# A change to a kernel

A Trainium2 kernel in Tile. Each change is traced through the code before it is run; then its result is given, and at the end why.

## The inputs

From the reference program:

~~~python
D_MODEL = 1024
BATCH = 1
SEQ = 512
DEPTH = 2
GRID_W = 64
CTX_LEN = 256
N_MIXERS = 2
N_ATTN_LAYERS = (DEPTH + N_MIXERS - 1) // N_MIXERS
N_RET_LAYERS = DEPTH // N_MIXERS
HEAD_DIM = 64
N_HEADS = D_MODEL // HEAD_DIM
N_KV_HEADS = N_HEADS // 4
GQA_GROUP = N_HEADS // N_KV_HEADS
WINDOW = 128
ATTN_BLOCK = 128
ATTN_PROJ = (N_HEADS + 2 * N_KV_HEADS) * HEAD_DIM
RET_HEADS = D_MODEL // 256
RET_QK_DIM = D_MODEL // RET_HEADS
RET_V_DIM = 2 * D_MODEL // RET_HEADS
RET_VWIDTH = 2 * D_MODEL
RET_CHUNK = 128
RET_PROJ = 2 * D_MODEL + 2 * RET_VWIDTH
D_FF = -(-8 * D_MODEL // (3 * 256)) * 256
ROPE_BASE = 10000.0
EPS = 1e-6
NEG_INF = -1e30
kernel_name = 'hybrid_swa_sink_retention_dit'
_drawn_inputs = setup_inputs
def setup_inputs(seed: int = 0) -> dict:
    key = jax.random.key(seed)
    ks = jax.random.split(key, 19)
    f32 = jnp.float32
    def nrm(k, shape, scale):
        return jax.random.normal(k, shape, f32) * scale
    gamma = 1.0 - 2.0 ** (-5.0 - np.arange(RET_HEADS))
    decay_init = jnp.asarray(np.log(gamma / (1.0 - gamma)), dtype=f32)
    return {
        'x': nrm(ks[0], (BATCH, SEQ, D_MODEL), 1.0),
        'c': nrm(ks[1], (BATCH, D_MODEL), 1.0),
        'ctx': nrm(ks[2], (BATCH, CTX_LEN, D_MODEL), 1.0),
        'c_ctx': nrm(ks[3], (D_MODEL,), 1.0),
        'ada_w': nrm(ks[4], (DEPTH, D_MODEL, 6 * D_MODEL), 0.5 * D_MODEL ** -0.5),
        'ada_b': nrm(ks[5], (DEPTH, 6 * D_MODEL), 0.02),
        'norm1_g': 1.0 + nrm(ks[6], (DEPTH, D_MODEL), 0.02),
        'norm2_g': 1.0 + nrm(ks[7], (DEPTH, D_MODEL), 0.02),
        'ffn_w_in': nrm(ks[8], (DEPTH, D_MODEL, 2 * D_FF), D_MODEL ** -0.5),
        'ffn_w_out': nrm(ks[9], (DEPTH, D_FF, D_MODEL), D_FF ** -0.5),
        'attn_w_qkv': nrm(ks[10], (N_ATTN_LAYERS, D_MODEL, ATTN_PROJ), D_MODEL ** -0.5),
        'attn_q_norm': 1.0 + nrm(ks[11], (N_ATTN_LAYERS, HEAD_DIM), 0.02),
        'attn_k_norm': 1.0 + nrm(ks[12], (N_ATTN_LAYERS, HEAD_DIM), 0.02),
        'attn_sink': nrm(ks[13], (N_ATTN_LAYERS, N_HEADS), 0.5),
        'attn_w_o': nrm(ks[14], (N_ATTN_LAYERS, N_HEADS * HEAD_DIM, D_MODEL), (N_HEADS * HEAD_DIM) ** -0.5),
        'ret_w_qkvg': nrm(ks[15], (N_RET_LAYERS, D_MODEL, RET_PROJ), D_MODEL ** -0.5),
        'ret_decay_logit': decay_init[None, None, :] + nrm(ks[16], (N_RET_LAYERS, 2, RET_HEADS), 0.01),
        'ret_gn_g': 1.0 + nrm(ks[17], (N_RET_LAYERS, RET_VWIDTH), 0.02),
        'ret_w_o': nrm(ks[18], (N_RET_LAYERS, RET_VWIDTH, D_MODEL), RET_VWIDTH ** -0.5),
    }
def setup_inputs(seed=0):
    import zlib
    import numpy as np
    out = dict(_drawn_inputs(seed))
    spreads = {}
    factors = {'norm1_g': 7.681,
     'norm2_g': 6.412,
     'attn_q_norm': 8.0,
     'attn_k_norm': 8.0,
     'attn_sink': 8.0,
     'ret_gn_g': 8.0}
    for name, (base, spread) in spreads.items():
        noise = np.random.default_rng([zlib.crc32(name.encode()), seed]).standard_normal(out[name].shape)
        drawn = base * np.exp(spread * noise) if base else spread * noise
        out[name] = jnp.asarray(drawn.astype(out[name].dtype))
    for name, factor in factors.items():
        out[name] = (out[name] * factor).astype(out[name].dtype)
    return out
~~~

## The kernel

This version passes the check below. Parts that the changes do not touch are left out, as marked.

~~~python
import math
from contextlib import ExitStack
import concourse.bass as bass
import concourse.tile as tile
from concourse import mybir
from concourse._compat import with_exitstack
F32 = mybir.dt.float32
F32R = mybir.dt.float32r
BF16 = mybir.dt.bfloat16
AF = mybir.ActivationFunctionType
ALU = mybir.AluOpType
P = 128
D = 1024
KT = D // P
# ... lines 15 to 42 left out
def dit_kernel(ctx, tc, xT, cT, crow, small, consts, masks, tabs0, tabs1, jtab, adaQ, adaN, adaT, wst, out):
    nc = tc.nc
    mult, add, sub = ALU.mult, ALU.add, ALU.subtract
# ... lines 46 to 50 left out
    rp = ctx.enter_context(tc.tile_pool(name="rp", bufs=1, reuse_waits="tile"))
    psJ = ctx.enter_context(tc.tile_pool(name="psJ", bufs=1, reuse_waits="tile", space=PSUM))
    def T(pool, cols, tag, bufs, dt=F32):
        return pool.tile([P, cols], dt, tag=tag, bufs=bufs, name=tag)
    def pj(n=512):
# ... lines 56 to 75 left out
    def after(ins, others):
        for o in others:
            tc.add_manual_dep(ins.ins, o.ins.name, order, reason="table set turn")
# ... lines 79 to 83 left out
        ins = nc.scalar.activation(*args, **kw)
# ... lines 85 to 88 left out
        ins = nc.scalar.activation(out_, in_, AF.Silu)
# ... lines 90 to 96 left out
    def w_raw(pool=None, bufs=2):
        raw = T(pool or rp, 1024, "wraw", bufs)
        nc.sync.dma_start(raw, wst[wpos[0]])
        wpos[0] += 1
        return raw
    def w_parts(pool, own=2):
        bufs = own
# ... lines 104 to 109 left out
    def next_w(pool, own=2, raw=None, behind=(), low=()):
        raw = raw or w_raw()
        hi, lo = w_parts(pool, own)
        after(nc.scalar.copy(hi, raw), behind)
        after(nc.vector.tensor_tensor(lo, raw, hi, op=sub), low)
        return hi, lo
    def mm3(o, w, x, first, last, behind=()):
        whi, wlo = w
        xhi, xlo = x
        after(nc.tensor.matmul(o, whi, xhi, start=first, stop=False), behind)
# ... lines 120 to 125 left out
        for k in range(KT):
            for w, o in zip(ws, os):
                ins = mm3(o, (w[0][:, k * P:(k + 1) * P], w[1][:, k * P:(k + 1) * P]), hs[k], k == 0, k == KT - 1)
            if k == at and between:
                between([ins])
    def split(t, hi, lo):
        nc.scalar.copy(hi, t)
        return nc.vector.tensor_tensor(lo, t, hi, op=sub)
    def load_stream(s, first=0, end=KT):
        res = []
        if s == 0:
            for k in range(KT):
                t = T(rp, 512, "res", 12)
                nc.sync.dma_start(t, xT[:, k, :])
                res.append(t)
        else:
            for k in range(first, end, 2):
                t = T(rp, 512, "res", 12)
                nc.sync.dma_start(t.rearrange("p (a n) -> p a n", a=2), cT[:, k:k + 2, :])
                res += [t[:, 0:SC], t[:, SC:2 * SC]]
        return res
    def t_sq(n):
        return T(rp, 512, "sq", 2)[:, :n]
    def t_hn(n):
        return T(rp, 512, "hn", 2)[:, :n]
    def t_y(s):
        return T(rp, NTOK[s], f"y{s}", 1)
    def neg_half_rstd(y, z, tot, count):
        first = lnexp(y, tot, AF.Ln, scale=1.0 / count, bias=eps)
        lnexp(y, y, AF.Exp, scale=-0.5)
        square = nc.scalar.activation(z, y, AF.Square, scale=0.5 / math.sqrt(count))
        nc.vector.scalar_tensor_tensor(z, tot, count * EPS, z, add, mult)
        nc.vector.scalar_tensor_tensor(y, z, -0.75, y, add, mult)
        return first, square
    ssq = [None, None]
    def add_square(s, k, t, c=slice(None), eng=nc.vector, tmp=t_sq, fresh=True):
        if k == 0:
            if fresh:
                ssq[s] = t_y(s)
            return nc.scalar.activation(ssq[s][:, c], t[:, c], AF.Square)
        sq = tmp(NTOK[s])[:, c]
        ins = nc.scalar.activation(sq, t[:, c], AF.Square)
        eng.tensor_tensor(ssq[s][:, c], ssq[s][:, c], sq, op=add)
        return ins
    def rms(s, c=slice(None), bank=pj, behind=()):
        y = ssq[s][:, c]
        n = y.shape[1]
        tot = bank()[:, :n]
        after(nc.tensor.matmul(tot, ones, y, start=True, stop=True), behind)
        return neg_half_rstd(y, t_sq(n), tot, D)
    hpool = [None]
    def t_h(s):
        return T(hpool[0], 512, ("h", "hc")[s], (16, 8)[s], F32R)
    def off_grid(pool, cols):
        nc.gpsimd.memset(T(pool, cols, "off%d" % cols, 1), 0.0)
    def h_tiles(s):
        hi = t_h(s)
        if s == 0:
            return hi, t_h(s)
        return hi[:, 0:SC], hi[:, SC:2 * SC]
    def modulate(l, s, which, k, res, h, c=slice(None), t=None, behind=()):
        y = ssq[s][:, c]
        if t is None:
            t = t_hn(y.shape[1])
        after(nc.vector.scalar_tensor_tensor(t, res[k][:, c], acol[l, s, which][:, k:k + 1], y, mult, mult), behind)
        hi, lo = h[0][:, c], h[1][:, c]
        b = mods[l, s][:, 3 * which, k:k + 1]
        nc.scalar.activation(hi, t, AF.Identity, bias=b)
        return nc.vector.scalar_tensor_tensor(lo, t, b, hi, add, sub)
    def norm_mod(l, s, which, res):
        h = []
        for k in range(KT):
            h.append(h_tiles(s))
            last = modulate(l, s, which, k, res, h[k])
        return h, last
    def gated_add(s, l, part, d, o, res):
        return nc.vector.scalar_tensor_tensor(res[d], o, mods[l, s][:, part, d:d + 1], res[d], mult, add)
    def cond_rows(pool):
        cr = T(pool, 2048, "crow", 1)
        nc.sync.dma_start(cr, crow.broadcast_to([P, 2048]))
# ... lines 206 to 214 stand in the diff
        for s in streams:
            junk = T(rp, 1024, "y0", 1, BF16) if l else T(room, 1024, "junk", 1, BF16)
            tiled.append(nc.vector.tensor_tensor_reduce(junk, w, cr[:, s * 1024:(s + 1) * 1024], 1.0,
                                                 sm_t[:, C_ADAB + l * 48 + j:C_ADAB + l * 48 + j + 1], mult, add,
                                                        mods[l, s][:, part, d:d + 1]))
            after(tiled[-1], behind)
    A = ExitStack()
    psA = A.enter_context(tc.tile_pool(name="psA", bufs=1, reuse_waits="tile", space=PSUM))
    hpool[0] = A.enter_context(tc.tile_pool(name="hA", bufs=1, reuse_waits="tile", side="right"))
    pT = lambda: T(psA, 512, "pT", 2)
    pO = lambda: T(psA, 512, "pO", 1)
    def cond_columns(pool):
        t = T(pool, 256, "ccol", 1).rearrange("p (k c) -> p k c", c=32)
        nc.vector.memset(t, 0.0)
        silu(t[:, :, 0:2], sm_t[:, C_C:C_C + 16].rearrange("p (k s) -> p k s", s=2))
        return t
    ccol = cond_columns(hpool[0])
    ln_exp_turn()
    def unit_load(u):
        w = []
        for kk in range(4):
            w.append(T(st_p, 1024, "adan", 8))
            nc.sync.dma_start(w[kk], adaN[u, kk])
        return [t[:, a * 512:(a + 1) * 512] for t in w for a in range(2)]
    def ada_unit(u, w, bank=pT, ccol=ccol):
        part, d0 = u // 2, u % 2 * 4
        o = bank()[:, 0:P]
        for k in range(KT):
            for j in range(4):
                nc.tensor.matmul(o[32 * j:32 * j + 32, :], ccol[:, k, :], w[k][:, j * P:(j + 1) * P],
                                 start=k == 0, stop=k == KT - 1)
        rows = t_sq(P)
        nc.scalar.copy(rows, o)
        def finish():
            t = bank()[:, 0:P]
            nc.tensor.transpose(t, rows, ident)
            tv = t.rearrange("p (j c) -> p c j", c=32)
            for s in range(2):
                nc.vector.tensor_tensor(mods[0, s][:, part, d0:d0 + 4], tv[:, s, :],
                                        sm_t[:, C_ADAB + 4 * u:C_ADAB + 4 * u + 4], op=add)
        return finish
    def ada_quarter_load(q):
        w = [T(st_p, 1024, "adan", 8) for _ in range(4)]
        for i in (2, 3, 0, 1):
            nc.sync.dma_start(w[i], adaQ[q, i // 2, i % 2])
        return w
    def quarter_product(o, w, part):
        for k2 in range(4):
            for j in range(4):
                k = 2 * k2 + j // 2
                c0 = (k % 4) * 256 + j % 2 * P
                nc.tensor.matmul(o[32 * j:32 * j + 32, part * P:(part + 1) * P], ccol[:, k, :],
                                 w[2 * part + k // 4][:, c0:c0 + P], start=k2 == 0, stop=k2 == 3)
    def quarter_columns(q, t, s, parts=(0, 1)):
        tv = t.rearrange("p (f h d c) -> p c h f d", f=2, h=2, d=2)
        bias = sm_t[:, C_ADAB:C_ADAB + 16].rearrange("p (f d) -> p f d", f=2)[:, :, 2 * q:2 * q + 2]
        f = slice(parts[0], parts[-1] + 1)
        col = mods[0, s][:, f, 2 * q:2 * q + 2]
        nc.vector.tensor_tensor(col, tv[:, s, 0, f], bias[:, f], op=add)
        nc.vector.tensor_tensor(col, tv[:, s, 1, f], col, op=add)
        if 1 in parts:
            fold_gain(0, s, 0, 2 * q, 2 * q + 2)
    def ada_quarter(q, w, copy, scale_fill, shift_fill, middle=None):
        o, t = pT()[:, 0:256], pT()[:, 0:256]
        scales, shifts = (T(st_p, P, "rows", 2) for _ in range(2))
        quarter_product(o, w, 1)
        copy(scales, o[:, P:])
        scale_fill()
        nc.tensor.transpose(t[:, P:], scales, ident)
        quarter_columns(q, t, 0, (1,))
        if middle:
            middle()
        quarter_product(o, w, 0)
        nc.scalar.copy(shifts, o[:, 0:P])
        shift_fill()
        nc.tensor.transpose(t[:, 0:P], shifts, ident)
        return lambda: quarter_columns(q, t, 0, (0,)), lambda: quarter_columns(q, t, 1)
    AK = ExitStack()
    akv = AK.enter_context(tc.tile_pool(name="akv", bufs=1, reuse_waits="tile"))
    psS = ExitStack()
# ... lines 295 to 297 left out
    h, raw = [[], []], []
# ... lines 299 to 302 left out
    def raw_cols(i, c):
        return raw[i][:, c] if i < 2 else raw[i][c.start // 512][:, c.start % 512:c.start % 512 + c.stop - c.start]
# ... lines 305 to 308 left out
    def low(i, c):
# ... lines 310 to 313 left out
    raw = [T(rp, 1024, "wraw", 2) for _ in range(2)]
    raw += [key_room(), key_room()]
# ... lines 316 to 384 left out
    def values(s, q, tiles=None):
# ... lines 386 to 399 left out
    def key_room_w(raw=None, behind=()):
        if raw is None:
            raw = w_raw()
            raw = raw[:, 0:512], raw[:, 512:1024]
        hi, lo = [], []
        for c in range(2):
            hi.append(T(akv, 512, "k", 8, F32R))
            lo.append(T(akv, 512, "k", 8, F32R))
            after(nc.scalar.copy(hi[c], raw[c]), behind)
            nc.vector.tensor_tensor(lo[c], raw[c], hi[c], op=sub)
# ... lines 410 to 439 left out
    with tc.manual_schedule(engines={mybir.EngineType.PE, mybir.EngineType.DVE, mybir.EngineType.Activation}):
# ... lines 441 to 452 left out
        hidden0(0, 0, 1, between=(lambda: low(0, quarters[0]), lambda: low(1, quarters[0])), shifts=c0)
# ... lines 454 to 456 left out
        low(2, HEAD)
# ... lines 458 to 462 left out
        hidden0(0, 2, 3, between=(lambda: low(0, quarters[1]), lambda: low(1, quarters[1])), shifts=c0, at=1)
        c1()
        high(2, BACK)
        low(2, BACK)
# ... lines 467 to 469 left out
        low(0, quarters[2])
        low(1, quarters[2])
# ... lines 472 to 481 left out
        low(3, HEAD)
        keys(0, 2)
        hidden0(1, 0, 1)
        low(0, quarters[3])
        low(1, quarters[3])
# ... lines 487 to 497 left out
        low(3, BACK)
# ... lines 499 to 511 left out
    with tc.manual_schedule(engines={mybir.EngineType.PE}):
# ... lines 513 to 520 left out
        ends.pop()()
# ... lines 522 to 525 left out
        ends.pop()()
# ... lines 527 to 541 left out
    def make_q(j, w=None, raw=None, behind=()):
        w = w or cut(next_w(None, 0, raw, behind, behind))
# ... lines 544 to 657 left out
        def turn(self, kis, heads, eng, behind=()):
# ... lines 659 to 711 left out
    for piece in make_q(1, raw=q_raw[1], behind=[key_last[1]]):
# ... lines 713 to 716 left out
    streams = []
    def load_streams():
        context = load_stream(1)
        streams.extend(((0, load_stream(0)), (1, context)))
# ... lines 721 to 739 left out
    def last_room_w():
        raw, lo = w_raw(), T(akv, 1024, "rope0", 1, F32R)
        hi = [T(akv, 512, "k", 8, F32R) for _ in range(2)]
        for c in range(2):
            cs = slice(512 * c, 512 * c + 512)
            after(nc.scalar.copy(hi[c], raw[:, cs]), copied[-1:])
            nc.vector.tensor_tensor(lo[:, cs], raw[:, cs], hi[c], op=sub)
        return [(hi[k // 4][:, k % 4 * P:k % 4 * P + P], lo[:, k * P:k * P + P]) for k in range(KT)]
    def out_part(s, d, k0, k1, bank=pj):
# ... lines 749 to 754 left out
        ins = gated_add(s, 0, 2, d, begun[s, d], streams[s][1])
        add_square(s, d, streams[s][1][d])
# ... lines 757 to 764 left out
    def unit_half():
        u, c, w = halves.pop()
# ... lines 767 to 782 left out
    end = lambda: ends.pop(0)()
# ... lines 784 to 803 left out
        behind = ()
# ... lines 805 to 822 left out
    PLAIN, ADA_FROM = 2, 4
# ... lines 824 to 830 left out
    (_, xr), (_, cres) = streams
# ... lines 832 to 853 left out
    F = ExitStack()
    psF = F.enter_context(tc.tile_pool(name="psF", bufs=1, reuse_waits="tile", space=PSUM))
    Q = ExitStack()
    hq = Q.enter_context(tc.tile_pool(name="hq", bufs=1, reuse_waits="tile", side="right"))
    fp = F.enter_context(tc.tile_pool(name="fp", bufs=1, reuse_waits="tile"))
# ... lines 859 to 862 left out
    tm = [fp32[k % 4][:, k // 4 * WIDE:(k // 4 + 1) * WIDE] for k in range(KT)]
    A = {(k, 0): parts(T(ep, 768, "aq", 8, F32R)) for k in range(KT)}
    A.update({(k, 1): parts(quarter()) for k in range(KT)})
    def latent_shape(w):
        h1 = THIRDS[0]
        for k in range(KT):
            t, b, (hi, lo) = tm[k], mods[0, 0][:, 3, k:k + 1], A[k, 0]
            nc.vector.scalar_tensor_tensor(t[:, 0:SX], xr[k], acol[0, 0, 1][:, k:k + 1], ssq[0], mult, mult)
            shaped.append((nc.scalar.activation(hi, t[:, h1], AF.Identity, bias=b),
                           nc.vector.scalar_tensor_tensor(lo, t[:, h1], b, hi, add, sub)))
            if k == 0:
                w.append(next_w(fp, 1))
    shaped, context_scaled = [], []
    def context_shape(behind):
        rms(1, behind=behind)
        for k in range(KT):
            for s, c in ((0, slice(384, SX)), (1, slice(SX, WIDE))):
                t = tm[k][:, c]
                if s:
                    context_scaled.append(nc.vector.scalar_tensor_tensor(t, cres[k], acol[0, 1, 1][:, k:k + 1], ssq[1],
                                                                         mult, mult))
                after(nc.scalar.activation(t, t, AF.Identity, bias=mods[0, s][:, 3, k:k + 1]), shaped[min(k + 2, KT - 1)][:1])
            split(tm[k][:, THIRDS[1]], *A[k, 1])
    park = T(fp, 2048, "crow", 1)
    def token_sums():
        h1, h2 = THIRDS
        for k in range(4):
            t1, t2 = tm[k], tm[k + 4]
            b1, b2 = (mods[0, 0][:, 3, i:i + 1] for i in (k, k + 4))
            stt = nc.vector.scalar_tensor_tensor
            nc.vector.tensor_tensor(t2[:, h2], t1[:, h2], t2[:, h2], op=add)
            stt(t1[:, h2], t1[:, h1], b1, t1[:, h2], add, sub)
            stt(t1[:, h1], t2[:, h2], b1, t1[:, h1], sub, sub)
            stt(park[:, k * 384:(k + 1) * 384], t2[:, h1], b2, t1[:, h1], add, sub)
            for n, t in ((1, t2[:, h2]), (3, t1[:, h2]), (2, t1[:, h1])):
                hi, lo = S[n, k] = parts(quarter())
                ins = nc.scalar.copy(hi, t)
                if n == 3:
                    thirds.append(ins)
                nc.vector.tensor_tensor(lo, t, hi, op=sub)
    def last_sum():
        for k in range(4):
            S[4, k] = parts(quarter())
            split(park[:, k * 384:(k + 1) * 384], *S[4, k])
    S, thirds = {}, []
    operand = {"11": lambda k: A[k, 0], "12": lambda k: A[k + 4, 0], "22": lambda k: A[k + 4, 1],
               **{n: (lambda k, n=n: S[n, k]) for n in (1, 2, 3, 4)}}
    def new_act():
        return T(ep, 2 * WIDE, "act", 5, F32R)
    def finish_half(a, i, t, up):
        nc.vector.tensor_tensor(t, t, up, op=mult)
        c = THIRDS[i]
        rounded[0] = nc.scalar.copy(a[:, c], t)
        return nc.vector.tensor_tensor(a[:, c.start + WIDE:c.stop + WIDE], t, a[:, c], op=sub)
    def project_half(w, i, tag):
        o = bank(tag)
        project(w, [A[k, i] for k in range(KT)], o)
        return o
    def gate_half(w, i):
        t = t_hn(384)
        silu(t, project_half(w, i, "X"))
        return t
    def plain(w, ts=()):
        a = new_act()
        ts = [*ts, *(gate_half(w[0], i) for i in range(len(ts), 2))]
        for i in range(2):
            finish_half(a, i, ts[i], project_half(w[1], i, "Y"))
        return a
    def first_two(w, w1):
        a, ts = new_act(), []
        for i in range(2):
            X, Y = bank("X"), bank("Y")
            project_pair(w, [A[k, i] for k in range(KT)], (X, Y), None if i else context_shape)
            t = t_sq(384)
            silu(t, X)
            finish_half(a, i, t, Y)
            if i == 0:
                ts.append(gate_half(w1[0], 0))
                w1.append(spare_w(context_scaled[3:4], context_scaled[3:4]))
        return a, plain(w1, ts)
# ... lines 943 to 951 stand in the diff
        l_, r_ = slice(0, 512), slice(512, 1024)
        b11 = w_parts(fp, 1)
        after(nc.scalar.copy(b11[0], g), copied_up if f == PLAIN + 1 else [])
        nc.vector.tensor_tensor(b11[1], g, b11[0], op=sub)
        t1 = T(fp, 512, "bhi", 1, F32R), T(fp, 512, "blo", 1, F32R)
        nc.vector.tensor_tensor(g[:, l_], u[:, l_], g[:, l_], op=sub)
        split(g[:, l_], *t1)
        nc.vector.tensor_tensor(g[:, l_], u[:, r_], g[:, l_], op=sub)
        nc.vector.tensor_tensor(g[:, r_], g[:, r_], g[:, l_], op=sub)
        b24 = w_parts(fp, 1)
        high = nc.scalar.copy(b24[0], g)
        half = nc.vector.tensor_tensor(b24[1], g, b24[0], op=sub)
        if middle:
            for ins in thirds:
                after(ins, [high])
            middle()
        nc.vector.tensor_tensor(u[:, l_], u[:, r_], u[:, l_], op=sub)
        b3 = w_parts(fp, 1)
        third = nc.scalar.copy(b3[0], u)
        nc.vector.tensor_tensor(b3[1], u, b3[0], op=sub)
        if cr:
            ada_next(half)
        X, Y, Z = bank("X"), bank("Y"), bank("Z")
        c11, c12, c22, c21 = t_hn(384), t_hn(384), t_sq(384), t_sq(384)
        a = new_act()
        product(Y, operand["11"], b11, 0, True)
        ins = [nc.scalar.copy(c11, Y)]
        after(rounded[0], ins)
        after(third, ins)
        product(X, operand["12"], b11, 512, True)
        nc.vector.tensor_tensor(c11, c11, X, op=add)
        silu(c11, c11)
        product(Y, operand[2], b24, 0, False)
        copies[:] = [nc.scalar.copy(c12, Y)]
        product(Z, operand[1], t1, 0, True)
        copies.append(nc.scalar.copy(c21, Z))
        product(Y, operand[3], b3, 0, False)
        copied_up[:] = [nc.scalar.copy(c22, Y)]
        nc.vector.tensor_tensor(c22, c22, c21, op=add)
        product(Z, operand[4], b3, 512, False)
        nc.vector.tensor_tensor(c12, c12, Z, op=add)
        finish_half(a, 0, c12, c11)
        last_product[0] = product(Y, operand["22"], b24, 512, False)
# ... lines 995 to 1004 stand in the diff
        for c in range(2):
            hi, lo = (T(ep, 768, "aq", 8, F32R)[:, 0:512] for _ in range(2))
            src = raw[:, 512 * c:512 * c + 512]
            after(nc.scalar.copy(hi, src), copies[:1])
            nc.vector.tensor_tensor(lo, src, hi, op=sub)
            w[0].append(hi)
            w[1].append(lo)
        copies.pop(0)
        return w
    def out_products(o, wd, c0, acts, c, step, behind=(), ks=None):
        gsz = len(acts)
        for k in ks or range(gsz):
            a, b = divmod(c0 + k * step, 512)
            ws = [x[a][:, b:b + P] if isinstance(x, list) else x[:, c0 + k * step:c0 + k * step + P] for x in wd]
            mm3(o, ws, (acts[k][:, c], acts[k][:, c.start + WIDE:c.stop + WIDE]), k == 0, k == gsz - 1,
                () if k else behind)
    def output(acts):
        nd = 1024 // (len(acts) * P)
        w = []
        for d in range(KT):
            if len(w) * nd <= d:
                w.append(next_w(fp, 1, raw_turn()))
            for s, res, c in streams:
                o = bank("Z")[:, 0:SC] if s else pj()
# ... lines 1029 to 1035 stand in the diff
            added.append(nc.vector.scalar_tensor_tensor(res[d][:, part], o, mods[0, s][:, 5, d:d + 1],
                                                        res[d][:, part], mult, add))
            add_square(s, d, res[d], part, eng=nc.gpsimd if s else nc.vector, fresh=fresh)
        for s, res, c, part in ((0, xr, HALVES[0], HALVES[0]), (1, cres, slice(SX, WIDE), slice(0, SC)),
                                (0, xr, HALVES[1], HALVES[1])):
            for d in range(KT):
# ... lines 1042 to 1047 stand in the diff
                else:
                    begun.append(o)
                    out_products(o, w[0], d * P, acts, c, 2 * P, last_product, range(3))
                    if not d:
                        continue
# ... lines 1053 to 1060 stand in the diff
                    rms(0, HALVES[0], lambda: bank("X"))
                elif d == 2 and c.start and not s:
                    rms(1, bank=lambda: bank("Y"))
    def unit(u):
        w = [T(hq, 768, "aq", 20)[:, 0:512] for _ in range(KT - 4 * (u == 11))]
        if u == 11:
            more = T(fp, 2048, "crow", 1)
            w += [more[:, i * 512:(i + 1) * 512] for i in range(4)]
# ... lines 1069 to 1078 stand in the diff
    w01 = [next_w(fp, 1)]
    latent_shape(w01)
    first = first_two(w01, [next_w(fp, 1, low=shaped[-1])])
    columns = cond_columns(hq)
    ends = [unit(10), unit(11)]
    token_sums()
    f, prev = 0, None
    for gsz in FFN_GROUPS:
        acts = []
        for i in range(gsz):
            if f < PLAIN:
                acts.append(first[f])
                if f == 1:
                    ends.pop(0)()
            else:
                a, end = seven(last_sum if f == PLAIN else None)
                acts.append(a)
                if f == PLAIN:
                    ends.pop(0)()
                    cr = cond_rows(fp)
                if i or f == PLAIN + 2:
                    ada_next(end)
            if i == 0 and prev is not None:
# ... lines 1102 to 1108 stand in the diff
    wsel[0] = 2
    last_output(prev)
    F.close()
    E.close()
    for l, s, w in ((1, 0, 0), (1, 1, 0), (1, 0, 1)):
        fold_gain(l, s, w)
    wsel[0] = 0
    R = ExitStack()
    hS = H.enter_context(tc.tile_pool(name="hS", bufs=1, reuse_waits="tile", side="right"))
    psR = R.enter_context(tc.tile_pool(name="psR", bufs=1, reuse_waits="tile", space=PSUM))
    qw = R.enter_context(tc.tile_pool(name="qw", bufs=1, reuse_waits="tile"))
    qa = R.enter_context(tc.tile_pool(name="qa", bufs=1, reuse_waits="tile"))
    qp = R.enter_context(tc.tile_pool(name="qp", bufs=1, reuse_waits="tile"))
    W4 = lambda n: T(psR, 512, n, 2)
    h_sum = [(T(hS, 512, "sA", 16, F32R), T(hS, 512, "sA", 16, F32R)) for _ in range(KT)]
    h_first = [T(hpool[0], 512, "aq", 12, F32R) for _ in range(4)]
    h_rest = [(T(hpool[0], 512, "aq", 12, F32R), T(hpool[0], 512, "aq", 12, F32R)) for _ in range(4)]
    chunk_base = wpos[0]
    def chunk(i, own=False):
        raw = T(qw, 1024, "wx", 4) if own else T(rp, 1024, "wraw", 2)
        nc.sync.dma_start(raw, wst[i])
        return raw
    def split_chunk(raw, behind=(), low=()):
        hi, lo = w_parts(qp)
        after(nc.scalar.copy(hi, raw), behind)
        last_split[0] = nc.vector.tensor_tensor(lo, raw, hi, op=sub)
        after(last_split[0], low)
        return hi, lo
    last_split, hm = [None], []
    def t_qk(dt=F32R):
        return T(hpool[0], 512, "qk", 8, dt)
    def operands(first, sums):
        def of(n):
            if isinstance(n, int):
                return lambda k: [a[:, HALVES[n % 2 if n < 3 else n == 3]] for a in sums[2 * k + (n in (2, 3))]]
            return lambda k: first(4 * (n[1] == "2") + k, int(n[0]) - 1)
        return of
    def token_sums(hm, part, sh2, sums, behind=()):
        q1, q2 = HALVES
        shift = mods[1, 0][:, part]
        nc.vector.tensor_tensor(sh2[:, 0:4], shift[:, 0:4], shift[:, 4:8], op=add)
        for k in range(4):
            t1, t2 = hm[k], hm[k + 4]
            after(nc.vector.scalar_tensor_tensor(t2[:, q2], t1[:, q2], sh2[:, k:k + 1], t2[:, q2], add, add), behind)
            nc.vector.tensor_tensor(t1[:, q2], t1[:, q1], t1[:, q2], op=sub)
            nc.vector.scalar_tensor_tensor(t1[:, q1], t2[:, q2], shift[:, k:k + 1], t1[:, q1], sub, sub)
            nc.vector.scalar_tensor_tensor(t2[:, q1], t2[:, q1], shift[:, k + 4:k + 5], t1[:, q1], add, sub)
            for i, t in enumerate((t2, t1)):
                last = split(t, *sums[2 * k + i])
        return last
    def first_quarters(k, half):
        if k < 4:
            return h_first[k][:, 0:SC], h_first[k][:, SC:2 * SC]
        return [a[:, HALVES[half]] for a in h_rest[k - 4]]
    quarter_of = operands(first_quarters, h_sum)
    def latent_norm(ks, half, behind=()):
        b, y, c = mods[1, 0], ssq[0], HALVES[half]
        for k in ks:
            if not half:
                hm.append(t_qk(F32))
            t = hm[k][:, c]
            after(nc.vector.scalar_tensor_tensor(t, xr[k][:, c], acol[1, 0, 0][:, k:k + 1], y[:, c], mult, mult), behind)
            if k < 4 and half:
                continue
            hi, lo = first_quarters(k, half)
            nc.scalar.activation(hi, t, AF.Identity, bias=b[:, 0, k:k + 1])
            nc.vector.scalar_tensor_tensor(lo, t, b[:, 0, k:k + 1], hi, add, sub)
    h_ctx = []
    def context_norm():
        h, last = norm_mod(1, 1, 0, cres)
        h_ctx.extend(h)
        return last
    def context_half(i):
        return lambda k: h_ctx[4 * i + k]
    def product_q(o, a, w, first):
        for k in range(4):
            xhi, xlo = a(k)
            for e in range(2):
                ws = slice(k * 256 + e * P, k * 256 + e * P + P)
                for i, (p, r) in enumerate(((w[0], xhi), (w[1], xhi), (w[0], xlo))):
# ... lines 1189 to 1191 left out
    def product_v(os, a, w, first, tiles=(0, 1)):
# ... lines 1193 to 1213 left out
    def strips(hd, behind=(), pieces=None):
# ... lines 1215 to 1242 left out
        ins = product_v(Y, quarter_of("11"), w, True, (0,))
# ... lines 1244 to 1256 left out
    b11, Yv, vt, ins = values_first(b11)
    rms(0, HALVES[1], bank=pj, behind=[ins])
    for hd in range(RH):
# ... lines 1260 to 1347 left out
        for ins in [] if hd else late:
# ... lines 1349 to 1458 left out
        def turned(c):
            for e, (hi, lo) in enumerate(yt):
# ... lines 1461 to 1463 left out
                low = nc.vector.scalar_tensor_tensor(lo[:, c], t, gn, hi[:, c], mult, sub)
            return high, low
# ... lines 1466 to 1506 left out
        def first_weights(room, behind=(), low=()):
            raw = w_raw()
            hi, lo = room()
            ahead.append((hi, lo))
            after(nc.scalar.copy(hi, raw), behind)
            after(nc.vector.tensor_tensor(lo, raw, hi, op=sub), low)
# ... lines 1513 to 1519 left out
        def second_norm(k, c, behind=()):
# ... lines 1521 to 1542 left out
        scaled.append(rms(0, HALVES[0], behind=behind)[1])
# ... lines 1544 to 1546 left out
    F = ExitStack()
    psF = F.enter_context(tc.tile_pool(name="psF", bufs=1, reuse_waits="tile", space=PSUM))
    fa = F.enter_context(tc.tile_pool(name="fa", bufs=1, reuse_waits="tile"))
    fp = F.enter_context(tc.tile_pool(name="fp", bufs=1, reuse_waits="tile"))
    ring += [rp, rp, hW, hW, fp, fp]
    wsel[0] = 4
    sh2 = T(fp, 16, "sh2", 1)
    sA = [(T(fp, 512, "sA", 16, F32R), T(fp, 512, "sA", 16, F32R)) for _ in range(KT)]
    off_grid(fp, 48)
# ... lines 1556 to 1563 left out
        muls.append(nc.vector.tensor_tensor(t, t, uo, op=mult))
# ... lines 1565 to 1580 left out
    def seven(added, behind=()):
        g, u = w_raw(fp, 2), w_raw()
        b11 = w_parts(fp, 4)
        b22 = T(hM, 512, "hm", 8, F32R), T(hM, 512, "hm", 8, F32R)
        b14, b32 = w_parts(fp, 4), w_parts(fp, 4)
        after(nc.scalar.copy(b11[0], g), behind)
        after(nc.vector.tensor_tensor(b11[1], g, b11[0], op=sub), behind)
        split(u[:, 512:1024], *b22)
        sums = quarter_sums(g, u)
        if added:
            after(sums[0], muls[-1:])
            after(sums[1], added[:1])
        for (hi, lo), t, i in ((b14, g, 1), (b32, u, 2)):
            after(nc.scalar.copy(hi, t), finished[-1:] if added else [])
            after(nc.vector.tensor_tensor(lo, t, hi, op=sub), added[i:i + 1])
        X, Y, Z = (T(psF, 512, n, 2)[:, 0:SC] for n in "XYZ")
# ... lines 1597 to 1619 left out
    def output(acts, final):
# ... lines 1621 to 1623 left out
        for d in range(KT):
            while len(w) * nd <= d:
                w.append(next_w(fp, 4))
# ... lines 1627 to 1631 left out
            added.append(gated_add(0, 1, 5, d, o, xr))
# ... lines 1633 to 1635 left out
    f, prev, added = 0, None, []
    for gsz in FFN_GROUPS:
        acts = []
        for i in range(gsz):
            if f < 2:
                acts.append(first[f])
            elif f == 2:
                w = [next_w(fp, behind=scaled), next_w(fp, behind=done[-1:], low=done[-1:])]
                token_sums(hm, 3, sh2, sA, done[7:8])
                acts.append(plain(w))
            else:
                acts.append(seven(added if f == 3 else [], finished[-1:] + added[2:3] if f == 4 else []))
# ... lines 1648 to 1708 left out
def _tables(np):
# ... lines 1710 to 1721 left out
    cr, sr, cc, sc = _angles(np, 64)
    cos = np.concatenate([cr, cr, cc, cc], 1).T
    sin = np.concatenate([-sr, sr, -sc, sc], 1).T
    tabs0 = np.stack([np.concatenate([cos, cos]), np.concatenate([sin, sin])], 1)
    cr, sr, cc, sc = _angles(np, 256)
    tabs1 = np.stack([np.concatenate([cr, cc], 1).T, np.concatenate([sr, sc], 1).T], 1)
# ... lines 1728 to 1776 left out
~~~

## The check

Each version is built for the chip and then run in the instruction-level simulator with its race detector on. The run must end, and the outputs must be finite and agree with the reference within bounds. A version can fail by a data race, a semaphore race, a deadlock, NaN or inf, wrong values, a read of memory that it has not written, or a refusal by the build. The simulator fills memory that was never written with NaN and refuses most reads of bytes that still belong to an earlier tile. Tile gives a tile its slot at its first write; tiles of one tag take their slots in the order in which the code first writes them, while other ready work may be reordered; a deadlock over slots is found when the kernel is built. The race detector takes semaphore waits and drains, with what follows from them, as order. Queue order serves between TensorE's matmuls and transposes, except in the row-tile case below; on another engine it does not order a compute instruction's write after an earlier compute instruction's read, whatever the distance. It also counts as data races, when nothing orders them, two engines on one PSUM bank and 32-partition quadrant, reads included; two matmuls from different row tiles of one tiling mode into one bank and quadrant; and two Pool instructions in which different Q7 cores both read or both write the same 16 partitions, the cores being counted from each operand's start partition. A wait on an engine's compute instruction covers its earlier compute instructions. Most reads of SBUF or PSUM bytes last written under another tensor's name are refused, padding included.

## Change 1, to the kernel above

~~~diff
--- before.py
+++ after.py
@@ -206,9 +206,10 @@
         for i in range(2):
             silu(cr[:, i * 1024:(i + 1) * 1024], cr[:, i * 1024:(i + 1) * 1024])
         return cr
-    tiled = []
+    tiled, tile_streams = [], []
     def ada_tile(l, part, d, streams, cr, behind, room, w=None):
         j = part * 8 + d
+        tile_streams.append(streams)
         if w is None:
             w = T(room, 1024, "adaw", 1 if l else 3)
         (nc.gpsimd if l else nc.sync).dma_start(w, adaT[l, j])
@@ -943,9 +944,10 @@
     def raw_turn():
         raws[0] += 1
         return w_raw(None if raws[0] % 3 else fp, 2 if raws[0] % 3 else 1)
-    def ada_next(behind):
-        if ada_q and f >= ADA_FROM:
-            ada_tile(*ada_q.pop(0), cr, [behind], fp)
+    def ada_next(behind, both=False):
+        q = both_q if both else ada_q
+        if q and f >= ADA_FROM:
+            ada_tile(*q.pop(0), cr, [behind], fp)
     last_product, copies, rounded, copied_up = [None], [], [None], []
     def seven(middle=None):
         g, u = raw_turn(), raw_turn()
@@ -995,10 +997,12 @@
         silu(c21, Y)
         return a, finish_half(a, 1, c22, c21)
     streams = ((0, xr, slice(0, SX)), (1, cres, slice(SX, WIDE)))
+    spared = []
     def spare_w(behind=(), low=()):
         raw, w = w_raw(), (T(fp, 1024, "wraw", 1, F32R), T(fp, 1024, "adaw", 1, F32R))
         after(nc.scalar.copy(w[0], raw), behind)
-        after(nc.vector.tensor_tensor(w[1], raw, w[0], op=sub), low)
+        spared[:] = [nc.vector.tensor_tensor(w[1], raw, w[0], op=sub)]
+        after(spared[0], low)
         return w
     def token_room_w():
         raw, w = raw_turn(), ([], [])
@@ -1029,7 +1033,7 @@
                 out_products(o, w[d // nd], d % nd * P, acts, c, nd * P)
                 ins = gated_add(s, 0, 5, d, o, res)
                 if cr and s == 0 and d % 2:
-                    ada_next(ins)
+                    ada_next(ins, True)
     def last_output(acts):
         w, added, begun = [], [], []
         def sum_up(s, d, o, res, part, fresh):
@@ -1042,6 +1046,9 @@
                 if len(w) * 2 <= d:
                     w.append((token_room_w, token_room_w, lambda: next_w(fp, 1, raw_turn()),
                               lambda: spare_w(added[1:2]))[len(w)]())
+                    if len(w) == 4:
+                        for ins in last_tile:
+                            after(ins, spared)
                 o = bank("Z")[:, 0:SC] if d % 2 else pj(SC)
                 if s or c.start or d > 1:
                     out_products(o, w[d // 2], d % 2 * P, acts, c, 2 * P, last_product)
@@ -1053,8 +1060,6 @@
                     for i, p in enumerate(begun):
                         out_products(p, w[0], i * P, acts, c, 2 * P, ks=(3,))
                     sum_up(s, 0, begun[0], res, part, True)
-                    for ins in tiled[-2:]:
-                        after(ins, added)
                 sum_up(s, d, o, res, part, s == 1 or c.start == 0)
                 if s and d == 2:
                     ln_exp_turn()
@@ -1069,10 +1074,10 @@
         for k in range(KT):
             nc.sync.dma_start(w[k], adaN[u, k // 2][:, k % 2 * 512:k % 2 * 512 + 512])
         return ada_unit(u, w, pj, columns)
-    ada_q = []
+    ada_q, both_q, last_tile = [], [], []
     for i in range(2 * KT):
         ada_q += [(1, 2 + (2 * i + e) // KT, (2 * i + e) % KT, (0,)) for e in range(2)]
-        ada_q.append((1, i // KT, i % KT, (0, 1)))
+        both_q.append((1, i // KT, i % KT, (0, 1)))
     wsel[0] = 0
     raws = [0]
     cr = None
@@ -1102,7 +1107,8 @@
                 output(prev)
             f += 1
         prev = acts
-    assert not ada_q
+    last_tile += tiled[-len(tile_streams[-1]):]
+    assert not ada_q and not both_q
     Q.close()
     H = ExitStack()
     hpool[0] = H.enter_context(tc.tile_pool(name="hR", bufs=1, reuse_waits="tile", side="right"))
~~~

### Trace

1. The hunks in order.
 - Hunk 1 adds `tile_streams`, to which `ada_tile` appends the stream tuple of each tile. It touches no memory.
 - Hunk 2: `ada_next` gets `both` and pops from `both_q` or `ada_q`. The tiles still go to tag "adaw" of `fp` and tag "y0" of `rp`.
 - Hunk 3: `spare_w` records its vector subtraction in `spared`. That instruction writes `T(fp, 1024, "adaw", 1, F32R)`.
 - Hunk 4: `output` passes `True`, so its tiles come from `both_q`.
 - Hunk 5: in `last_output`, once `len(w) == 4`, each of `last_tile` is put after `spared`.
 - Hunk 6 removes `after(ins, added)` for `tiled[-2:]`.
 - Hunk 7 splits the queue: 32 one-stream entries and 16 two-stream entries.
 - Hunk 8 fills `last_tile` after the group loop and asserts that both queues are empty.

2. Queue counts: does either assertion fire? `range(2 * KT)` is 16 trips, so `ada_q` gets 32 entries and `both_q` 16. `D_FF` is 11 * 256 = 2816, which is 22 blocks of 128. `FFN_GROUPS` is not printed, but `act` has 5 slots, and while `output(prev)` runs the previous group plus one new act are alive, so groups hold at most 4. `last_output` multiplies k = 0..3, so the last group has 4. Six groups such as 2, 4, 4, 4, 4, 4 fit.

3. By hand with that grouping, starts are f = 0, 2, 6, 10, 14, 18. `if cr: ada_next(half)` pops for f = 4..21, which is 18. `ada_next(end)` pops for f >= 4 when `i` is nonzero or f is 4: 18 less the starts 6, 10, 14, 18, which is 14. The sum is 32, the length of `ada_q`. `output` at f = 2 pops nothing because `f >= ADA_FROM` fails; at 6, 10, 14 and 18 it pops at d = 1, 3, 5, 7, so 16, the length of `both_q`. If a group instead started at f = 4, the `PLAIN + 2` clause would keep 32, and a fifth output would find `both_q` empty and skip. Neither assertion is a suspect under these groupings.

4. Which instruction is `last_tile`? The final pop is at f = 21, i = 3, through `ada_next(end)`: entry i = 15, e = 1, giving part 2 + 31 // 8 = 5, d = 7, streams `(0,)`. So `tile_streams[-1]` has length 1 and `tiled[-1:]` is the single `tensor_tensor_reduce` of that tile. It reads `w` and `cr`, and writes the bf16 junk tile and `mods[1, 0][:, 5, 7:8]`. All operands are in SBUF and on the engine as before, so legality is unaltered. The entries still cover stream 0 of parts 2 to 5 and both streams of parts 0 and 1, as the old single queue did.

5. Where does that tile's `w` live? `ada_next` calls `ada_tile(*q.pop(0), cr, [behind], fp)` without `w`, so the line is `w = T(room, 1024, "adaw", 1 if l else 3)` with l = 1 and room `fp`: tag "adaw", one slot. The GpSimd DMA fills it and `tiled[-1]` reads it. That slot is released only when `tiled[-1]` has read it.

6. Removed edge: does the loss of `after(ins, added)` expose anything? The old edge ordered the last two reductions after the first gated add. The reduction's junk is tag "y0" with one slot, and `add_square` with `fresh` makes the next "y0" tile, whose `Square` must wait for that junk to be released. This slot wait comes from Tile, not from the removed edge, so no data order is lost there. It matters in the next steps only as another instruction behind `tiled[-1]`.

7. New edge: does `after(ins, spared)` fit the slots? The trips in `last_output` for s = 0, `HALVES[0]`: d = 0 and 2 take `token_room_w`, d = 4 takes `next_w`, d = 6 takes `spare_w(added[1:2])`. After that append `len(w) == 4`, so the loop runs once, at d = 6. `spared[:] =` has by then replaced the record left by the call in `first_two`; it holds the subtraction just traced. The helper `after(ins, others)` makes `ins` follow `others`, as its use with `behind` shows. So the reduction `tiled[-1]` must follow this `spared[0]`.

8. What does `spared[0]` itself need? It is `nc.vector.tensor_tensor(w[1], raw, w[0], op=sub)`, and `w[1]` is `T(fp, 1024, "adaw", 1, F32R)`. This is the first write of that tile, so it is where the tile gets its slot. The tag has one slot in the same pool `fp`, and the preceding tenant is the last ada tile from step 5. Could an alternative slot serve? `bufs` is 1 at both call sites, and the pool and tag are identical, so no.

9. The circle is therefore:
 - `spared[0]` needs the "adaw" slot, held by the last ada tile;
 - that tile is released after its reader `tiled[-1]`;
 - `tiled[-1]` is now ordered after `spared[0]`.

 Both are Vector instructions, and no reordering breaks the circle, since first writes of one tag keep code order. The old edge had no such loop: `added[0]` needs only the output product, the gate column and the residual.

10. Could the edge be empty? `last_tile` is extended before `last_output(prev)` is called, and `tiled` is nonempty. The list is not reassigned, so the loop sees one instruction. `spared` also has one element.

11. The same edge closes a second loop. `spare_w(added[1:2])` puts its high copy after `added[1]`, and `spared[0]` reads that copy. `added[1]` is the add for d = 1. The first loop needs no such help.

12. Weighing: the queue split counts out, and the operands and memory are unchanged. Ranked first, and certain on every schedule, is the one-slot "adaw" cycle between the last reduction and the subtraction in `spare_w`. The forecast is that the build finds a deadlock over slots before any simulation.

Verdict before the run: it deadlocks (chance of passing: 3 in 100).

### Result

The version deadlocked.

~~~text
DeadlockException: Deadlock detected!
Tile adaw_9208 (needed by I-9210, InstTensorTensor from kernel.py::1004) is waiting for a slot of tag 'adaw' (without tag= or offset=, a tile's tag is its name) of pool 'fp' (bufs=1); all of that tag's slots are held by adaw_9070.
Tile sq_9162 (needed by I-9163, InstActivation from kernel.py::167) is waiting for a slot of tag 'sq' (without tag= or offset=, a tile's tag is its name) of pool 'rp' (bufs=2); all of that tag's slots are held by sq_9118, sq_9145.
Tile wraw_9710 (needed by I-9711, InstDMACopy from kernel.py::1135) is waiting for a slot of tag 'wraw' (without tag= or offset=, a tile's tag is its name) of pool 'rp' (bufs=2); all of that tag's slots are held by wraw_9205, wraw_9704.
Tile pj_9389 (needed by I-9390, InstMatmult from kernel.py::119) is waiting for a slot of tag 'pj' (without tag= or offset=, a tile's tag is its name) of pool 'psJ' (bufs=2); all of that tag's slots are held by pj_9211, pj_9355.
Tile Z_9404 (needed by I-9405, InstMatmult from kernel.py::119) is waiting for a slot of tag 'Z' (without tag= or offset=, a tile's tag is its name) of pool 'psF' (bufs=2); all of that tag's slots are held by Z_9228, Z_9372.
If the tiles on a line above must be live at the same time, raise bufs= for their tag or give some of them another tag.
  line 1778, in kernel: with tile.TileContext(nc) as tc:
~~~

## Trying a fix

Step 9 found this fault: the message's `adaw_9208`, first written by the `spare_w` subtraction I-9210 (line 1004), waits for the one slot held by `adaw_9070`, the last ada tile, whose reader follows `spared`. The edge must start before that subtraction; `added[1]`, which already gates the high copy, does.

~~~diff
--- before.py
+++ after.py
@@ -1049,5 +1049,5 @@
                     if len(w) == 4:
                         for ins in last_tile:
-                            after(ins, spared)
+                            after(ins, added[1:2])
                 o = bank("Z")[:, 0:SC] if d % 2 else pj(SC)
                 if s or c.start or d > 1:
~~~

`added[1]` needs only its product, gate column and residual, not the "adaw" or "y0" slot, so the last reduction can run, free both, and let the subtraction and the `Square` follow. The queue split stays, and both assertions held, since the build got past them. The new risk is a chain one add longer than in the passing kernel, through "Z" and "y0"; no circle shows there. A race hidden by the deadlock remains possible. Chance of passing: 88 in 100.

The patched version passed the check.

The run confirms that the slot circle is gone and that the longer chain through `added[1]` holds; it was not run on a chip. The patch cures the fault for the check, but gives up placing the last reduction behind the `spare_w` subtraction. Apart from `after(spared[0], low)`, which needs no such list, no edge uses the record in `spared` now, and it could be removed. "The edge must start before that subtraction" is too strong: a separate slot would also break the circle.

## Why change 1 failed

What decides is Tile's slot rule, read with the printed code: in a tag with one slot, the first write of the next tile waits for the last reader of the tile before it. An edge that puts that reader behind that write cannot be met. Before the change, the edge was added when `added` held only the first gated add, which touches no "adaw" tile.

On a chip. The build stops while the instructions are being ordered, so no program exists and nothing reaches a chip.

The trace in hindsight. The forecast was right, and steps 7 to 9 decided it. Steps 2 and 3 rested on an assumed grouping, since `FFN_GROUPS` is not printed; under it 18 + 14 = 32 and 4 * 4 = 16 recount correctly. The patched version keeps both queues and their assertion and passes, so the queue split itself is sound.

The first sentence of step 11 is false: it says that the edge closes a second loop, through `added[1]`. In the printed code `added[1]` does not wait for `tiled[-1]`. The copy behind `added[1]`, the subtraction and the reduction form a chain, not a circle. The patched version bears this out: it puts the reduction itself behind `added[1]` and passes.

To carry over. When a manual dependency is added to an instruction that uses a one-slot tile, check that the instruction it must follow neither makes the first write of a later tile of that tag nor waits, directly or through others, for such a write.
